# A change to a kernel

A Trainium2 kernel in raw Bass. Each change is traced through the code before it is run; then its result is given, and at the end why.

## The inputs

From the reference program:

~~~python
D_MODEL = 1024
BATCH = 1
SEQ = 512
DEPTH = 2
DEC_BATCH = 8
DEC_SEQ = 8
PAST_LEN = 1024
PAGE_SIZE = 128
LRU_WIDTH = 256
LRU_BLOCKS = 4
LRU_BW = LRU_WIDTH // LRU_BLOCKS
CONV_WIDTH = 4
LRU_C = 8.0
MLA_HEADS = 8
Q_RANK = 256
KV_RANK = 128
QK_NOPE = 64
QK_ROPE = 32
V_HEAD = 64
ROPE_THETA = 10000.0
Q_BLOCK = 128
GLA_HEADS = 4
GLA_DK = 32
GLA_DV = 64
GLA_GATE_RANK = 16
GLA_TAU = 16.0
GLA_CHUNK = 16
MLA_WIDTH = MLA_HEADS * V_HEAD
GLA_WIDTH = GLA_HEADS * GLA_DV
MIX_WIDTH = LRU_WIDTH + MLA_WIDTH + GLA_WIDTH
IN_SIZES = (LRU_WIDTH, LRU_WIDTH, Q_RANK, KV_RANK, QK_ROPE,
            GLA_HEADS * GLA_DK, GLA_HEADS * GLA_DK, GLA_WIDTH, GLA_GATE_RANK, GLA_WIDTH)
IN_COLS = sum(IN_SIZES)
N_GROUPS = 4
EXPERTS_PER_GROUP = 8
N_EXPERTS = N_GROUPS * EXPERTS_PER_GROUP
TOP_K = 2
D_EXPERT = 256
EPS = 1e-6
kernel_name = 'hymba_rglru_mla_gla_hmoe_step'
F32 = jnp.float32
~~~

The reference program's inputs, by name, type and shape:

~~~text
x_prompt: float32 [1, 512, 1024]
x_sample: float32 [8, 8, 1024]
cache_ckv: float32 [2, 80, 128, 128]
cache_kpe: float32 [2, 80, 128, 32]
page_table: int32 [8, 8]
state_conv: float32 [2, 8, 3, 256]
state_lru: float32 [2, 8, 256]
state_gla: float32 [2, 8, 4, 32, 64]
norm1_g: float32 [2, 1024]
w_in: float32 [2, 1024, 1712]
conv_w: float32 [2, 4, 256]
conv_b: float32 [2, 256]
lru_wa: float32 [2, 4, 64, 64]
lru_ba: float32 [2, 256]
lru_wi: float32 [2, 4, 64, 64]
lru_bi: float32 [2, 256]
lru_lambda: float32 [2, 256]
q_norm_g: float32 [2, 256]
w_uq: float32 [2, 256, 768]
kv_norm_g: float32 [2, 128]
w_uk: float32 [2, 128, 8, 64]
w_uv: float32 [2, 128, 8, 64]
gla_wa2: float32 [2, 16, 128]
gla_ba: float32 [2, 128]
gla_norm_g: float32 [2, 64]
out_norm_g: float32 [2, 1024]
w_out: float32 [2, 1024, 1024]
norm2_g: float32 [2, 1024]
router_wg: float32 [2, 1024, 4]
router_bg: float32 [2, 4]
router_we: float32 [2, 1024, 32]
router_be: float32 [2, 32]
w_gate: float32 [2, 32, 1024, 256]
w_up: float32 [2, 32, 1024, 256]
w_down: float32 [2, 32, 256, 1024]
final_norm_g: float32 [1024]
~~~

## The kernel

This version passes the check below. Parts that the changes do not touch are left out, as marked.

~~~python
from contextlib import ExitStack
import numpy as np
import concourse.bass as bass
from concourse import mybir
F32 = mybir.dt.float32
BF16 = mybir.dt.bfloat16
I32 = mybir.dt.int32
U32 = mybir.dt.uint32
ALU = mybir.AluOpType
ACT = mybir.ActivationFunctionType
AX_X = mybir.AxisListType.X
P = 128
DEPTH, D, SEQ, NB, NQ = 2, 1024, 512, 8, 8
NS = NB * NQ
T = SEQ + NS
TT = 5
KT = D // P
HALF = T // 2
PAGE, NPAGE = 128, 8
HEADS, NOPE, ROPE, VH = 8, 64, 32, 64
GH, GDK, GDV, CH = 4, 32, 64, 16
NCH = SEQ // CH
EXPERTS, GROUPS, EPG, DE = 32, 4, 8, 256
# ... lines 24 to 35 left out
_o = np.cumsum([0, 256, 256, 256, 128, 32, 128, 128, 256, 16, 256])
# ... lines 37 to 39 left out
Z_ORDER = [4, 5, 6, 7, 0, 1, 2, 3, 8, 9, 10, 11, 12, 13]
ATT_STEPS = HEADS * 4 + 4
STATE_STEPS = (0, 1, 2, 4, 6)
INTER_STEP = STATE_STEPS[-1] + 1
# ... lines 44 to 49 stand in the diff
def rows_of(t):
    return P if t < TT - 1 else NS
# ... lines 52 to 58 stand in the diff
V_CW, V_CB, V_BA, V_BI, V_LAM, V_QN, V_KN, V_GB, V_GN, V_ON, V_SC, V_SL = (
    0, 8, 10, 12, 14, 16, 18, 19, 20, 21, 29, 77)
V_END = 93
def constants():
    c = np.zeros((P, C_END), np.float32)
    i = np.arange(P)
    c[:, C_ID:C_ID + P] = np.eye(P)
    c[:, C_TRI:C_TRI + P] = i[:, None] < i[None, :]
    c[:, C_ONE:C_ONE + P] = 1.0
    c[:, C_BLK:C_BLK + P] = (i[:, None] // GDV) == (i[None, :] // GDV)
# ... lines 69 to 74 stand in the diff
    ang = pos[None, :] * inv[i % half][:, None]
    sign = np.where(i % ROPE < half, -1.0, 1.0)[:, None]
    co, si = np.cos(ang), np.sin(ang) * sign
    c[:, C_EVEN:C_EVEN + T] = np.concatenate([np.ones((NOPE, T)), co[0:ROPE], si[0:ROPE]])
    c[:, C_ODD:C_ODD + T] = np.concatenate([si[0:ROPE], co[0:ROPE], np.ones((NOPE, T))])
    c[:, C_SEL:C_SEL + P] = i[:, None] % ROPE == i[None, :] % ROPE
    c[:, C_IOTA:C_IOTA + P] = i[None, :]
    c[:, C_CM:C_CM + 8] = i[:, None] // CH == np.arange(8)[None, :]
    c[:, C_CM + 8:C_CM + 16] = i[:, None] // NQ == np.arange(8)[None, :]
    c[:, C_QM:C_QM + GH] = (i[:, None] // GDK == np.arange(GH)[None, :]) * GDK ** -0.5
    for k in range(2):
        c[:, C_TOK + k:C_TOK + 2 * TT:2] = i[:, None] + P * np.arange(TT)[None, :] + k * T - EMPTY
    c[:, C_HALF] = 2 * EMPTY + i // SLOTS
# ... lines 88 to 90 left out
    m = np.zeros((P, M_END), np.float32)
    m[:, M_CAUSAL:M_CAUSAL + P] = np.where(i[None, :] <= i[:, None], 0.0, NEG)
    b2, q = i // 64, i % NQ
    for p in range(4):
        kb, kk = np.arange(NS) // NQ, np.arange(NS) % NQ
        ok = (kb[None, :] == (2 * p + b2)[:, None]) & (kk[None, :] <= q[:, None])
        m[:, M_SAMPLE + p * NS:M_SAMPLE + (p + 1) * NS] = np.where(ok, 0.0, NEG)
    m[:, M_ID:M_ID + P] = np.eye(P)
# ... lines 99 to 115 left out
def psum_plan():
    keys = [("hn", t, g) for t in range(3) for g in range(2)]
    for m, h in z_steps():
# ... lines 119 to 123 left out
        if m == Z_X + 1:
            keys += [("qsum", 0), ("qsum", 1), ("kvsum", 0), ("kvsum", 1), ("kr", 0), ("kr", 1)]
            keys += [("gate", 0, k) for k in range(3)]
        if m == Z_Y + 1:
            keys += [("q", hd, h) for hd in range(HEADS) for h in range(2)]
            keys += [("gate", 1, k) for k in range(3)]
            keys += [("alpha", h) for h in range(2)]
            keys += [("kn", p) for p in range(4)]
        if m == Z_GV + 1:
            keys += [("vtok", n) for n in range(3)]
    keys += [("ktok", n) for n in range(2)]
    for s in range(ATT_STEPS):
        keys += list(attention_order(s))
        if s < 4:
            keys += [("v", s)]
        if s == 1:
            keys += [("qa", 0), ("qa", 1), ("ctok",), ("qp", 0), ("qp", 1)]
        if s in STATE_STEPS:
            keys += [("delta", STATE_STEPS.index(s))]
        if s == INTER_STEP:
            keys += [("inter", g) for g in range(3)]
        for p, at in enumerate(SAMPLE_AT):
            if s == at:
                keys += [("ss", p, k) for k in range(3)]
            if s == at + 3:
                keys += [("sp", p, k) for k in range(3)] + [("sv", p)]
            if s == at + 6:
                keys += [("svt", p)]
        if s in DP_STEPS:
            d = DP_STEPS.index(s)
            keys += [("dp", d, 0), ("dp", d, 1)]
            if d < NQ:
                keys += [("ds", d)]
        if s == GN_STEP:
            keys += [("gnorm", j, h) for j in range(2) for h in range(2)]
        if s == EARLY_STEP + 1:
# ... lines 160 to 169 stand in the diff
    place = {k: (n % 8, n // 8) for n, k in enumerate(plan)}
    assert len(place) == len(plan)
    uses = [sum(1 for b, _ in place.values() if b == k) for k in range(8)]
    with ExitStack() as ctx:
        def sb(name, shape, dt=F32):
            return ctx.enter_context(nc.sbuf_tensor(name, shape, dt))
        def sem(name):
            return ctx.enter_context(nc.semaphore(name))
        cst = sb("cst", [P, C_END])
        mask = sb("mask", [P, M_END], BF16)
        x = sb("x", [P, TT, D])
        vec = sb("vec", [P, V_END])
# ... lines 182 to 188 stand in the diff
        re = sb("re", [P, 15616])
        rf = sb("rf", [P, 5280])
        rg = sb("rg", [P, 12288])
        pages = sb("pages", [1, NB * NPAGE], I32)
        blocks = sb("blocks", [1, 128], I32)
        slots = sb("slots", [P, TABLE], U32)
        slot_now = [sb(f"slot_now{k}", [P, 1], U32) for k in range(2)]
        homes = sb("homes", [P, TABLE], U32)
        home_now = [sb(f"home_now{k}", [P, 1], U32) for k in range(2)]
        bank = [ctx.enter_context(nc.psum_tensor(f"bank{b}", [P, 512], F32)) for b in range(8)]
        ident, tri, ones, blk64 = (cst[:, k:k + P] for k in (C_ID, C_TRI, C_ONE, C_BLK))
        turn_by = [cst[:, k:k + T] for k in (C_EVEN, C_ODD)]
        sel = cst[:, C_SEL:C_SEL + P]
        iota = cst[:, C_IOTA:C_IOTA + P]
        idb = mask[:, M_ID:M_ID + P]
        def cut(region, at, *dims):
            n = int(np.prod(dims))
            v = region[:, at:at + n]
            if len(dims) == 1:
                return v
            names = "abcd"[:len(dims)]
            return v.rearrange(f"p ({' '.join(names)}) -> p {' '.join(names)}",
                               **{k: d for k, d in zip(names, dims)})
        hT = cut(ra, 0, KT, T)
        vt = cut(ra, 0, 4, HEADS * VH)
        pT = [cut(ra, 2048, 10, P), cut(ra, 3328, 10, P), cut(rf, 3900, 10, P)]
        xg = [cut(ra, 0, 512), cut(rf, 4096, 512)]
        ysb = [cut(rb, 512, 512), cut(rf, 4608, 512)]
        rows_now = wlru[:, :]
        win = cut(rb, 0, 4, KT, P)
        wout = [cut(rg, 0, KT, 512), cut(ra, 0, KT, 512)]
        xT = cut(rb, 0, 4, 2, SLOTS)
        act1 = cut(rb, 1024, P)
        act2 = cut(rb, 1280, P)
        actT = cut(rb, 1536, 2, SLOTS)
        warm = cut(rb, 1800, 1)
# ... lines 225 to 247 left out
        xs = cut(re, 12416, 2, D)
# ... lines 249 to 291 left out
        S = {n: sem(n) for n in names}
# ... lines 293 to 295 left out
        wout_in = [sem(f"wout{k}_in") for k in range(2)]
# ... lines 297 to 301 left out
        def begin(pe, L, key):
            b, n = place[key]
            if L * uses[b] + n > 0:
                pe.wait_ge(read[b], L * uses[b] + n)
            return bank[b]
        def done(ins, key):
            ins.then_inc(full[place[key][0]], 1)
        def take(eng, L, key):
            b, n = place[key]
            eng.wait_ge(full[b], L * uses[b] + n + 1)
            return bank[b]
        def give(ins, key):
            ins.then_inc(read[place[key][0]], 1)
        def after(eng, L, key):
            b, n = place[key]
            eng.wait_ge(read[b], L * uses[b] + n + 1)
        def steps(eng, name):
            count = [0]
            def link(ins):
                count[0] += 1
                ins.then_inc(S[name], 1)
                eng.wait_ge(S[name], count[0])
            return link
        halves = [slice(0, HALF), slice(HALF, T)]
        gaT = cut(re, 14592, T)
        eps_col = sm[:, 210:211]
        sums, rsums, peaks = (sm[:, k:k + 16] for k in (220, 236, 252))
        merged = [outA[:, 0, :], outA[:, 1, :]] + [outB[:, k, :] for k in range(4)] + [outC[:, 0, :], outC[:, 1, :]]
        x_in = [sem(f"x{t}_in") for t in range(TT)]
        rows_out = [sem(f"rows_out{k}") for k in range(2)]
# ... lines 332 to 338 stand in the diff
        r_gi, r_ei = (cut(rb, 380 + 40 * k, TT, 8).bitcast(U32) for k in range(2))
        r_gid, r_sum, r_two = (cut(rb, 460 + 5 * k, TT) for k in range(3))
        r_eid = cut(rb, 475, TT, 2)
        r_gone = cut(rb, 485, TT, GROUPS)
        r_diff = cut(rb, 505, TT, GROUPS + 1)
        r_any, r_rank, r_hi = (cut(rb, 530 + 160 * k, TT, EXPERTS) for k in range(3))
        r_h2, r_l2 = (cut(rb, 1010 + 10 * k, 2 * TT) for k in range(2))
        r_nb = cut(rb, 1062, EXPERTS)
        r_tot = cut(rb, 3800, TT, EXPERTS)
        r_tab = cut(rb, 1094, 100)
        r_pairs = cut(rb, 4000, 32)
        r_sel, r_prod = (cut(rb, 1200 + 320 * k, TT, 2, EXPERTS) for k in range(2))
        r_home, r_second = (cut(rb, 1200 + 160 * k, TABLE) for k in range(2))
        r_lo1 = cut(rb, 1840, 2 * TT, P)
        r_hi1 = cut(rb, 3120, 2 * TT, TABLE)
        def xs_free(eng, n, t):
            if n < 2 * DEPTH and n % 2 == 0 and t >= 2:
                take(eng, n // 2, ("hn", t - 2, 1))
            if n % 2 == 1 and n > 1:
# ... lines 358 to 369 stand in the diff
            even = eng.value_load(blocks[0:1, 66:67], min_val=0, max_val=DEPTH * (MAXBLK + 1))
            pairs = (eng.value_load(blocks[0:1, 65:66], min_val=EXPERTS, max_val=MAXBLK) + 1) >> 1
            return even, pairs
        def key_rows(eng, copy, L, p):
            bk, key = take(eng, L, ("kn", p)), ("kn", p)
            copy(kt[0:NOPE, 2 * p, :], bk[0:NOPE, :])
            give(copy(kt[NOPE:P, 2 * p + 1, :], bk[NOPE:P, :]), key)
        @block.sync
        def _(sp):
            for t in range(TT):
                src = a["x_prompt"][t * P:(t + 1) * P, :] if t < 4 else a["x_sample"]
                sp.dma_start(x[:rows_of(t), t, :], src).then_inc(x_in[t], 16)
                if t == 0:
                    sp.dma_start(gain, a["norm1_g"][0:1, :].to_broadcast([P, D])).then_inc(S["gain_in"], 16)
                if t == 1:
                    sp.dma_start(cst[:, :], a["cst"]).then_inc(S["const_in"], 16)
                    sp.dma_start(rf[:, 0:M_END], a["msk"]).then_inc(S["mask_in"], 16)
            sp.dma_start(pages[:, :], a["page_table"]).then_inc(S["mask_in"], 16)
            def load_gain(n, row):
                if n > 0:
                    sp.wait_ge(S["xs_ready"], TT * n)
                sp.dma_start(gain, row.to_broadcast([P, D])).then_inc(S["gain_in"], 16)
            for L in range(DEPTH):
# ... lines 393 to 395 left out
                for n, m in enumerate(Z_ORDER):
                    if n >= 4:
                        take(sp, L, ("z", Z_ORDER[n - 4], 1))
                    sp.dma_start(cut(rb, (n % 4) * 1024, 1024), a["win"][L, m]).then_inc(win_in[n % 4], 16)
                    if n == 4:
                        sp.dma_start(cut(re, 13568, 512), a["ukT"][L]).then_inc(S["uk_in"], 16)
                        sp.dma_start(uk, a["uk"][L]).then_inc(S["uk_in"], 16)
                        sp.dma_start(uv, a["w_uv"][L]).then_inc(S["uv_in"], 16)
                    if n == 3:
                        if L > 0:
                            sp.wait_ge(S["combined"], TT * L)
                        sp.dma_start(cut(re, 1152, 2048), a["wq"][L]).then_inc(S["wq_in"], 16)
# ... lines 408 to 410 left out
                        sp.dma_start(wrt[:, :], a["wrt"][L]).then_inc(S["router_in"], 16)
# ... lines 412 to 431 left out
                sp.dma_start(wout[0], wo_rows[:, :, 0:512]).then_inc(wout_in[0], 16)
                take(sp, L, ("pv", 3))
                sp.dma_start(wout[1], wo_rows[:, :, 512:1024]).then_inc(wout_in[1], 16)
# ... lines 435 to 440 left out
                def load_gate_up(e, s):
                    region, at = wgu_at[s]
                    sp.dma_start(cut(region, at, 4, 1024), expert_weights(e, slice(0, 4))).then_inc(wgu_in[s], 16)
# ... lines 444 to 463 stand in the diff
                if L + 1 < DEPTH:
                    load_gain(2 * L + 2, a["norm1_g"][L + 1:L + 2, :])
                else:
                    load_gain(2 * DEPTH, a["final_norm_g"].rearrange("(a d) -> a d", a=1))
                done_before = sp.value_load(blocks[0:1, 99:100], min_val=0, max_val=DEPTH * MAXBLK)
                def reload_slot(g, s):
# ... lines 470 to 472 left out
                    load_gate_up(g * RING + s, s)
                    load_down(g * RING + s, s)
# ... lines 475 to 483 left out
                for n in range(2 * TT):
                    t, k = n // 2, n % 2
                    r, at = rows_of(t), k * T + t * P
                    sp.dma_start(ygat[:r, n, :], y_rows[at:at + r, :]).then_inc(ygat_in[n], 16)
# ... lines 488 to 491 left out
            for t in range(TT):
                r = rows_of(t)
                sp.wait_ge(S["xs_ready"], TT * 2 * DEPTH + t + 1)
                dst = o["y_prompt"][t * P:(t + 1) * P, :] if t < 4 else o["y_sample"]
                sp.dma_start(dst, xs[:r, t % 2, :]).then_inc(y_out[t % 2], 16)
            sp.wait_ge(y_out[0], 48)
            sp.wait_ge(y_out[1], 32)
            for n in ("ckv_out", "kpe_out", "ctail_out", "lru_out"):
# ... lines 500 to 502 left out
        def _(pool):
            pool.wait_ge(S["mask_in"], 32)
            nc.gpsimd.tensor_copy(mask[:, :], rf[:, 0:M_END]).then_inc(S["mask_cast"], 1)
            pool.wait_ge(S["mask_cast"], 1)
            for L in range(DEPTH):
# ... lines 508 to 534 left out
                pool.dma_start(o["ckv"][L], ckvT).then_inc(S["ckv_out"], 16)
# ... lines 536 to 545 left out
                pool.dma_start(o["kpe"][L], kpeT[0:ROPE, :]).then_inc(S["kpe_out"], 16)
# ... lines 547 to 557 left out
                for n in range(4 * TT):
                    t, h = n // 4, n % 4
                    r, cm = rows_of(t), C_CM + (8 if t == TT - 1 else 0)
# ... lines 561 to 564 left out
                    nc.gpsimd.tensor_tensor(
                        gmsk[n % 8][:r, :].rearrange("p (c e) -> p c e", c=8),
                        vtok[:r, t, h * GDV:(h + 1) * GDV].unsqueeze(1).to_broadcast([r, 8, GDV]),
                        cst[:r, cm:cm + 8].unsqueeze(2).to_broadcast([r, 8, GDV]), ALU.mult) \
# ... lines 569 to 572 left out
                for d in range(1, CH):
# ... lines 574 to 580 left out
                        cumP[:, :, d:CH], cumP[:, :, 0:n], ALU.subtract)
                    if d < NQ:
                        n = NQ - d
                        last = nc.gpsimd.tensor_tensor(
# ... lines 585 to 593 stand in the diff
                def pause(cell):
                    nc.gpsimd.tensor_tensor(sm[0:1, cell:cell + 1], cst[0:1, 0:1], cst[0:1, 0:1], ALU.mult)
                def next_slots(k, block):
                    nc.gpsimd.tensor_copy(slot_now[k][:, :], slots[:, block]).then_inc(S["slot_copied"], 1)
# ... lines 598 to 638 left out
                    pause(217 + k)
        @block.scalar
        def _(act):
            link = steps(act, "scalar_steps")
# ... lines 643 to 653 stand in the diff
                    x_done(act, n, t)
                    link(fn(junk[:r, :], x[:r, t, :], ACT.Square, accum_out=sm[:r, t:t + 1]))
                    fn(sm[:r, 5 + t:6 + t], sm[:r, t:t + 1], ACT.Sqrt, scale=1.0 / D, bias=eps_col[:r]) \
                        .then_inc(S["ssq_ready"], 1)
# ... lines 658 to 663 stand in the diff
                    give(fn(dst, bk[:, 0:HALF], ACT.Ln, scale=1.0 / n, bias=eps_col), key)
                for key, dst, n, signal in what:
                    after(act, L, key)
                    fn(dst, dst, ACT.Exp, scale=-0.5).then_inc(S[signal], 1)
            xc, R, I, C, H = lru
            def gates(L, t):
# ... lines 670 to 674 left out
                for k, dst in ((0, R), (1, I)):
                    last = fn(dst[:, SEQ:].rearrange("p (b c) -> p b c", c=NQ + 1)[:, :, 1:],
                              bk[:, k * NS:(k + 1) * NS].rearrange("p (b q) -> p b q", q=NQ), ACT.Tanh,
# ... lines 678 to 692 left out
            for L in range(DEPTH):
                norm_sums(2 * L)
                for g in range(2):
                    half_out(L, "hn", TT - 1, g)
# ... lines 697 to 782 left out
                def squares(slots):
                    for n in slots:
                        fn(osq[:, n, :], merged[MERGE_ORDER[n]], ACT.Square).then_inc(S["osq_ready"], 1)
# ... lines 786 to 788 left out
                for s in range(ATT_STEPS):
# ... lines 790 to 815 left out
                    if s == 1:
                        for e in range(2):
                            bk = take(act, L, ("qa", e))
                            give(copy(qas[:, :, :].rearrange("p b (h e q) -> p e h b q", e=2, q=NQ)[:, e],
                                      bk[:, 0:4 * NS].rearrange("p (h b q) -> p h b q", b=NB, q=NQ)), ("qa", e))
                        bk = take(act, L, ("ctok",))
                        give(copy(ctok[:NS, :], bk[:NS, 0:P]), ("ctok",))
                        for e in range(2):
                            bk = take(act, L, ("qp", e))
                            give(copy(qp[:, :, :].rearrange("p b (h e q) -> p e h b q", e=2, q=NQ)[:, e],
                                      bk[:, 0:4 * NS].rearrange("p (h b q) -> p h b q", b=NB, q=NQ)), ("qp", e))
                    if s >= 10 and (s - 2) % 8 == 0:
# ... lines 828 to 831 left out
                        give(copy(spread, bk[:, :]), ("rs", p))
                    for p, at in enumerate(SAMPLE_AT):
                        if s == at + 1:
# ... lines 835 to 837 left out
                        if s == at + 3:
                            probabilities_out(p)
                        if s == at + 6:
# ... lines 841 to 847 left out
                        group_rstds(0, 2)
                act.wait_ge(S["out_b"], L + 1)
                for p in range(4):
                    after(act, L, ("pv", p))
# ... lines 852 to 859 stand in the diff
                def rows_transposed(n):
                    act.wait_ge(S["rows_turned"], n)
                    copy(xT, bank[0][:, :].rearrange("p (k h n) -> p k h n", k=4, h=2)).then_inc(S["xt_ready"], 1)
                done_before = act.value_load(blocks[0:1, 99:100], min_val=0, max_val=DEPTH * MAXBLK)
# ... lines 864 to 872 left out
        def _(dve):
            V = nc.vector
            link = steps(dve, "vector_steps")
            def norm_rows(n, tiles):
                dve.wait_ge(S["gain_in"], 16 * (n + 1))
# ... lines 878 to 884 stand in the diff
            link(V.memset(sm[:, :], 0.0))
            V.memset(eps_col, EPS).then_inc(S["final_ready"], 1)
            dve.wait_ge(S["final_ready"], 1)
            dve.wait_ge(S["const_in"], 16)
            for L in range(DEPTH):
                if L == 0:
                    norm_rows(0, range(TT))
# ... lines 892 to 1074 left out
                def inter_out(g):
                    bk, key = take(dve, L, ("inter", g)), ("inter", g)
                    n, at = (256, 256 * g) if g < 2 else (NS, SEQ)
                    give(V.tensor_copy(oacc[:, :, at:at + n], bk[:, 0:2 * n].rearrange("p (j n) -> p j n", j=2)), key)
                    after(dve, L, key)
                def chunked(v, n, at, k):
                    size, part = (CH, v[:, 0:SEQ]) if k == 0 else (NQ, v[:, SEQ:T])
# ... lines 1082 to 1145 left out
                def normed_groups(slots, ready):
                    dve.wait_ge(S["ors_ready"], 6 * L + ready)
                    for n in slots:
                        k, g = MERGE_ORDER[n], (0, 0, 2, 2, 1, 1, 1, 1)[n]
                        V.scalar_tensor_tensor(merged[k], merged[k], vec[:, V_ON + k:V_ON + k + 1], ors[:, g, :],
                                               ALU.mult, ALU.mult).then_inc(S["merged"], 1)
                products(0)
                for s in range(ATT_STEPS):
# ... lines 1154 to 1158 left out
                    if s > 0 and s % 8 == 0:
                        at = 8 * ((s // 8 - 1) % 2)
                        for w in range(s - 8, s):
                            after(dve, L, ("s", w // 4, w % 4))
                        V.reciprocal(rsums[:, at:at + 8], sums[:, at:at + 8]).then_inc(S["rs_ready"], 1)
# ... lines 1164 to 1168 left out
                    if s in STATE_STEPS:
                        states(STATE_STEPS.index(s))
                    if s + 1 in DP_STEPS[1:]:
                        products(DP_STEPS.index(s + 1))
# ... lines 1173 to 1176 left out
                    if s - 1 in DP_STEPS:
                        accumulate(DP_STEPS.index(s - 1))
                    for p, at in enumerate(SAMPLE_AT):
                        if s == at:
                            sample_max(p)
                        if s == at + 1:
                            sample_divide(p)
                        if s == at + 4:
# ... lines 1185 to 1189 left out
                    if s == GN_STEP + 1:
                        for j in range(2):
                            for h, cols in enumerate(halves):
# ... lines 1193 to 1197 left out
                        link(V.scalar_tensor_tensor(gout, gw, 1.0, gout, ALU.add, ALU.mult))
                        V.scalar_tensor_tensor(outC, gout, 0.5, oacc, ALU.mult, ALU.mult).then_inc(S["out_c"], 1)
                bk = take(dve, L, ("uvs",))
                give(V.tensor_copy(outB[:, :, SEQ:T], bk[:, 0:4 * NS].rearrange("p (j n) -> p j n", j=4)), ("uvs",))
# ... lines 1202 to 1219 stand in the diff
                bk = take(dve, L, ("logits",))
                V.tensor_tensor(r_log[:, 0:4, :], bk[:, 0:144].rearrange("p (t n) -> p t n", t=4),
                                rbias[:, :].unsqueeze(1).to_broadcast([P, 4, 36]), ALU.add)
                give(V.tensor_tensor(r_log[:NS, 4, :], bk[:NS, 144:180], rbias[:NS, :], ALU.add), ("logits",))
                after(dve, L, ("logits",))
# ... lines 1225 to 1234 left out
                for g in range(GROUPS):
                    part = r_log[:, :, GROUPS + EPG * g:GROUPS + EPG * (g + 1)]
                    link(V.tensor_tensor(r_part, part, r_gone[:, :, g:g + 1].to_broadcast([P, TT, EPG]), ALU.mult))
# ... lines 1238 to 1258 left out
                give(V.tensor_copy(r_tot, bk[:, 160:320].rearrange("p (t e) -> p t e", t=TT)), ("rank",))
# ... lines 1260 to 1337 left out
                for n in range(2 * TT):
                    t, k = n // 2, n % 2
                    r = rows_of(t)
# ... lines 1341 to 1346 left out
                    if k == 1:
                        dve.wait_ge(S["ygat_used"], 2 * TT * L + n + 1)
                        V.memset(sm[:, 205:206], 0.0).then_inc(S["combined"], 1)
                        if t > 0:
                            norm_rows(2 * L + 2, (t - 1,))
                norm_rows(2 * L + 2, (TT - 1,))
        @block.tensor
        def _(pe):
            mm, tr = nc.tensor.matmul, nc.tensor.transpose
            pe.wait_ge(S["const_in"], 16)
            pe.wait_ge(S["mask_cast"], 1)
# ... lines 1358 to 1364 stand in the diff
                            ins = tr(bk[:, k * P:k * P + r], normed(n, t)[:r, (4 * g + k) * P:(4 * g + k + 1) * P],
                                     ident[:r, :r])
                        done(ins, (kind, t, g))
            for L in range(DEPTH):
                transpose_rows(L, "hn", 2 * L, range(3))
                for t in range(3):
                    for g in range(2):
                        after(pe, L, ("hn", t, g))
                def gate_products(t):
# ... lines 1374 to 1376 left out
                    for k in range(2):
                        bk = begin(pe, L, ("gate", t, k))
                        done(mm(bk[:, :], wlru[:, (2 * k + t) * P:(2 * k + t + 1) * P], lru[0][:, 0:SEQ],
                                start=True, stop=True), ("gate", t, k))
                    bk = begin(pe, L, ("gate", t, 2))
                    for k in range(2):
                        ins = mm(bk[:, k * NS:(k + 1) * NS], wlru[:, (2 * k + t) * P:(2 * k + t + 1) * P], xcs,
                                 start=True, stop=True)
                    done(ins, ("gate", t, 2))
                for m, h in z_steps():
                    n = Z_ORDER.index(m)
                    if h == 1 and n == 0:
                        for t in range(3, TT):
                            for g in range(2):
                                after(pe, L, ("hn", t, g))
                    pe.wait_ge(win_in[n % 4], 16 * (L * WUSES[n % 4] + n // 4 + 1))
                    mrows, cols = 80 if m == Z_PE else P, halves[h]
                    bk = begin(pe, L, ("z", m, h))
                    for k in range(KT):
                        ins = mm(bk[:mrows, 0:HALF], win[:, n % 4, k, :mrows], hT[:, k, cols],
                                 start=k == 0, stop=k == KT - 1)
                    done(ins, ("z", m, h))
# ... lines 1399 to 1519 left out
                def sample_values(p):
                    for k in range(3):
                        after(pe, L, ("ss", p, k))
                    for k in range(3):
                        bk = begin(pe, L, ("sp", p, k))
                        if k < 2:
                            for j in range(4):
                                at = (4 * k + j) * P
# ... lines 1528 to 1581 left out
                for s in range(ATT_STEPS):
                    for key in attention_order(s):
                        kind, hd = key[0], key[1]
# ... lines 1585 to 1623 left out
                    for p, at in enumerate(SAMPLE_AT):
                        if s == at:
# ... lines 1626 to 1631 left out
                        if s == at + 3:
                            sample_values(p)
                        if s == at + 6:
                            sample_turn(p)
                    if s in DP_STEPS:
                        offset_sums(DP_STEPS.index(s))
# ... lines 1638 to 1644 left out
                bk = begin(pe, L, ("uvs",))
                for hd in range(HEADS):
                    ins = mm(bk[64 * (hd % 2):64 * (hd % 2) + 64, NS * (hd // 2):NS * (hd // 2 + 1)],
                             uv[:, hd * VH:(hd + 1) * VH], qas[:, :, NQ * hd:NQ * (hd + 1)], start=True, stop=True)
                done(ins, ("uvs",))
                def out_products(bk, n, t, slots):
                    r = rows_of(t)
                    for i in slots:
                        k = MERGE_ORDER[i]
                        if n == 0 and t == 0:
                            pe.wait_ge(S["merged"], 8 * L + i + 1)
# ... lines 1656 to 1685 stand in the diff
                for at, weights in ((0, tri), (TT * EXPERTS, ones)):
                    mm(bk[:, at:at + 128], weights, r_any[:, 0:4, :], start=True, stop=True)
                    ins = mm(bk[:, at + 128:at + 160], weights[:NS, :], r_any[:NS, 4, :], start=True, stop=True)
                done(ins, ("rank",))
                bk = begin(pe, L, ("table",))
                for n in range(2 * TT):
                    r = rows_of(n // 2)
                    pe.wait_ge(S["place_ready"], 2 * TT * L + n + 1)
                    ins = mm(bk[:, 0:TABLE], r_lo1[:r, n, :], r_hi1[:r, n, :], start=n == 0, stop=n == 2 * TT - 1)
                done(ins, ("table",))
                after(pe, L, ("table",))
                pe.wait_ge(S["route_ready"], L + 1)
                def rows_transpose(n):
                    pe.wait_ge(S["staged"], n)
                    for k in range(4):
                        ins = tr(bank[0][:, k * P:(k + 1) * P], rows_now[:, k * P:(k + 1) * P], ident)
# ... lines 1702 to 1704 left out
                def expert(g, s):
# ... lines 1706 to 1709 left out
                    with pe.Fori(0, count) as c:
                        pe.wait_ge(wgu_in[s], (g + loads) * 16)
                        pe.wait_ge(S["xt_ready"], ever + c + L + 1)
                        for k in range(KT):
                            for h in range(2):
                                ins = mm(bank[2][SLOTS * h:SLOTS * (h + 1), 0:DE], xT[:, k % 4, k // 4, :],
                                         wgu[s][:, k, h * DE:(h + 1) * DE], start=k == 0, stop=k == KT - 1)
# ... lines 1717 to 1719 left out
                        tr(bank[4][:, 0:P], act2, ident).then_inc(S["at_done"], 1)
# ... lines 1721 to 1736 left out
                for name in ("gu_done", "rows_turned", "at_done", "down_done"):
                    mm(bank[7][0:1, 0:1], ident[:, 0:1], ident[:, 0:1], start=True, stop=True).then_inc(S[name], 1)
# ... lines 1739 to 1745 left out
def lay_out(i):
    f = {k: np.asarray(v) for k, v in i.items()}
    cst, msk = constants()
# ... lines 1749 to 1751 left out
    down = f["w_down"].reshape(DEPTH, EXPERTS, 2, P, D).transpose(0, 1, 3, 2, 4).reshape(DEPTH, EXPERTS, P, 2 * D)
    d["w_moe"] = np.concatenate([gate_up, down], axis=3).reshape(DEPTH, EXPERTS, P, 6, D).transpose(0, 1, 3, 2, 4)
    d["w_uv"] = d["w_uv"].reshape(DEPTH, P, HEADS * VH)
    d["x_prompt"] = f["x_prompt"].reshape(SEQ, D)
    d["x_sample"] = f["x_sample"].reshape(NS, D)
    d["cst"], d["msk"] = cst, msk
    def cols(v):
        return np.moveaxis(v.reshape(DEPTH, -1, P), 1, 2)
    d["vecs"] = np.concatenate([
        cols(f["conv_w"]), cols(f["conv_b"]), cols(f["lru_ba"]), cols(f["lru_bi"]), cols(f["lru_lambda"]),
        cols(f["q_norm_g"]), cols(f["kv_norm_g"]), cols(f["gla_ba"]),
        cols(np.tile(f["gla_norm_g"], (1, 2))), cols(f["out_norm_g"]),
        cols(f["state_conv"].reshape(DEPTH, NB, 3, 2, P).transpose(0, 3, 1, 2, 4)),
        cols(f["state_lru"].reshape(DEPTH, NB, 2, P).transpose(0, 2, 1, 3)),
    ], axis=2)
    w = f["w_in"]
    pad = np.zeros((DEPTH, D, P - 2 * ROPE - 16), np.float32)
    kpe = w[..., K_PE:K_PE + ROPE]
    w = np.concatenate([
        w[..., X_LRU:C_Q + 256], w[..., C_KV:C_KV + P],
        kpe[..., 16:], kpe[..., :16], kpe, w[..., G_A:G_A + 16], pad,
        w[..., G_Q:G_V + 256], w[..., G_O:G_O + 256]], axis=2)
    d["win"] = w.reshape(DEPTH, KT, P, ZT, P).transpose(0, 3, 2, 1, 4).reshape(DEPTH, ZT, P, KT * P)
    q = f["w_uq"].reshape(DEPTH, 2, P, HEADS, NOPE + ROPE)
    pe = q[..., NOPE:]
    rot = np.concatenate([pe[..., 16:], pe[..., :16]], axis=-1)
    tiles = np.concatenate([q[..., :NOPE], pe, rot], axis=-1)
    tiles[:, :, :, 1::2] = np.concatenate([rot, pe, q[..., :NOPE]], axis=-1)[:, :, :, 1::2]
    d["wq"] = tiles.reshape(DEPTH, 2, P, HEADS * P).transpose(0, 2, 1, 3).reshape(DEPTH, P, 2048)
    d["uk"] = f["w_uk"].reshape(DEPTH, P, HEADS * NOPE)
    d["ukT"] = f["w_uk"].transpose(0, 2, 3, 1).reshape(DEPTH, 4, P, P).transpose(0, 2, 1, 3).reshape(DEPTH, P, 512)
    bd = np.zeros((DEPTH, P, 2, 2, P), np.float32)
    for g, name in enumerate(("lru_wa", "lru_wi")):
        for n in range(4):
            r = slice(64 * (n % 2), 64 * (n % 2) + 64)
# ... lines 1787 to 1793 stand in the diff
    d["page_table"] = f["page_table"].reshape(1, NB * NPAGE)
    d["state_gla"] = f["state_gla"].transpose(0, 2, 3, 1, 4).reshape(DEPTH, P, NB, GDV)
    return {k: np.ascontiguousarray(d[k]) for k in _INS}
def hand_back(r):
    y, ckv, kpe = r["y_prompt"].reshape(1, SEQ, D), r["ckv"].transpose(0, 2, 1), r["kpe"].transpose(0, 2, 1)
    conv = r["conv"].transpose(0, 3, 2, 1).reshape(DEPTH, 27, 256)
    lru = r["lru"].transpose(0, 3, 2, 1).reshape(DEPTH, 9, 256)
    return (
        y, r["y_sample"].reshape(NB, NQ, D),
        ckv[:, None, :SEQ], kpe[:, None, :SEQ],
        ckv[:, SEQ:].reshape(DEPTH, NB, NQ, P), kpe[:, SEQ:].reshape(DEPTH, NB, NQ, ROPE),
        conv[:, None, :3], conv[:, 3:].reshape(DEPTH, NB, 3, 256),
        lru[:, None, 0], lru[:, 1:],
        r["gla_p"].reshape(DEPTH, 1, GH, GDK, GDV),
        r["gla_s"].reshape(DEPTH, GH, GDK, NB, GDV).transpose(0, 3, 1, 2, 4),
    )
def kernel(**inputs):
# ... lines 1811 to 1814 left out
    a = {n: nc.dram_tensor(f"in_{n}", v.shape, mybir.dt.from_np(v.dtype), kind="ExternalInput").ap()
         for n, v in arrays.items()}
    o = {n: nc.dram_tensor(f"out_{n}", s, F32, kind="ExternalOutput").ap() for n, s in _OUTS.items()}
# ... lines 1818 to 1820 left out
~~~

## The check

Each version is built for the chip and then run in the instruction-level simulator with its race detector on. The run must end, and the outputs must be finite and agree with the reference within bounds. A version can fail by a data race, a semaphore race, a deadlock, NaN or inf, wrong values, a read of memory that it has not written, or a refusal by the build. The simulator fills memory that was never written with NaN and refuses most reads of bytes that still belong to an earlier tile.

## Change 1, to the kernel above

~~~diff
--- before.py
+++ after.py
@@ -44,6 +44,7 @@
 DP_STEPS = [INTER_STEP + 1 + d + d // 12 for d in range(CH)]
 SAMPLE_AT = (14, 19, 24, 29)
 EARLY_STEP = 30
+ROWS_ORDER = (4, 0, 1, 2, 3)
 MERGE_ORDER = (0, 1, 6, 7, 2, 3, 4, 5)
 NORM_GROUPS = {0: (0, 2, 256), 2: (2, 4, 256), 1: (4, 8, 512)}
 GN_STEP = DP_STEPS[-1] + 2
@@ -52,7 +53,8 @@
 C_ID, C_TRI, C_ONE, C_BLK, C_BM = 0, 128, 256, 384, 512
 C_EVEN, C_ODD, C_IOTA, C_CM, C_QM, C_TOK, C_RST = 768, 1344, 1920, 2048, 2064, 2068, 2078
 C_HALF = 2078 + T
-C_SEL = C_HALF + 1
+C_PAIR = C_HALF + 1
+C_SEL = C_PAIR + 36
 C_END = C_SEL + P
 M_CAUSAL, M_SAMPLE, M_ID = 0, 128, 384
 M_END = 512
@@ -69,6 +71,7 @@
     for j in range(2):
         head = 2 * j + i // GDV
         c[:, C_BM + j * P:C_BM + (j + 1) * P] = (i[:, None] // GDK == head[None, :]) * GDK ** -0.5
+    c[:, C_PAIR:C_PAIR + 36] = i[:, None] % 64 == np.arange(36)[None, :]
     pos = np.concatenate([np.arange(SEQ), np.tile(PAGE * NPAGE + np.arange(NQ), NB)]).astype(np.float32)
     half = ROPE // 2
     inv = (np.float32(10000.0) ** (-np.arange(half, dtype=np.float32) / half)).astype(np.float32)
@@ -160,10 +163,10 @@
             keys += [("osum", g, h) for g in (0, 2) for h in range(2)]
     keys += [("uvs",)] + [("wo", 0, t) for t in range(3)]
     keys += [("osum", 1, h) for h in range(2)]
-    keys += [("wo", 0, t) for t in range(3, TT)] + [("wo", 1, t) for t in range(TT)]
-    keys += [("hm", t, g) for t in range(2) for g in range(2)] + [("logits",)]
-    keys += [("hm", t, g) for t in range(2, TT) for g in range(2)]
-    keys += [("rank",), ("table",)]
+    keys += [("wo", 0, 3), ("wos",)]
+    for n, t in enumerate(ROWS_ORDER[:4]):
+        keys += [("wo", 1, n), ("hm", t, 0), ("hm", t, 1)]
+    keys += [("lt", 0), ("hm", 3, 0), ("hm", 3, 1), ("lt", 1), ("logits",), ("rank",), ("table",)]
     return keys
 def hybrid_step(nc, a, o):
     plan = psum_plan()
@@ -182,7 +185,7 @@
         sm = sb("sm", [P, 268])
         wlru = sb("wlru", [P, 4 * P])
         wa2 = sb("wa2", [P, P])
-        wrt = sb("wrt", [P, KT * 36])
+        wrt = sb("wrt", [P, KT * 64])
         rbias = sb("rbias", [P, 36])
         ra = sb("ra", [P, 4608])
         rb = sb("rb", [P, 4096])
@@ -332,7 +335,9 @@
         y_out = [sem(f"y_out{k}") for k in range(2)]
         ygat_in = [sem(f"ygat_in{k}") for k in range(2 * TT)]
         WUSES = [sum(1 for n in range(ZT) if n % 4 == k) for k in range(4)]
-        xs2 = [xs[:, 0, :], xs[:, 1, :], cut(rf, 0, D), cut(rf, 3510, D), cut(rf, 1206, D)]
+        xs2 = [xs[:, 0, :], xs[:, 1, :], cut(rf, 0, D), cut(rf, 3510, D), cut(re, 3072, D)]
+        hmT = [cut(re, 0, KT, 3 * P), cut(rb, 2048, KT, P + NS)]
+        lgT = cut(rb, 1200, T)
         acc = [0]
         r_log = cut(rb, 0, TT, 36)
         r_g, r_g8, r_e, r_e8, r_part = (cut(rb, 180 + 40 * k, TT, 8) for k in range(5))
@@ -358,12 +363,25 @@
                 eng.wait_ge(rows_out[t % 2], 16 * (n // 2) * (3 if t % 2 == 0 else 2))
             if n == 2 * DEPTH and t >= 2:
                 eng.wait_ge(y_out[t % 2], 16 * (t // 2))
+        def tiles(n):
+            return ROWS_ORDER if n % 2 == 1 else range(TT)
+        def turn(n, t):
+            return TT * n + (ROWS_ORDER.index(t) if n % 2 == 1 else t) + 1
+        def turned(kind, t, g):
+            r = rows_of(t)
+            if kind == "hn":
+                return hT[:, 4 * g:4 * g + 4, t * P:t * P + r]
+            at = t * P if t < 3 else (t - 3) * P
+            return hmT[t // 3][:, 4 * g:4 * g + 4, at:at + r]
         def normed(n, t):
             return xs2[t] if n % 2 == 1 else xs[:, t % 2, :]
         def x_done(eng, n, t):
             if n % 2 == 1:
-                after(eng, n // 2, ("wo", 0, t))
-                after(eng, n // 2, ("wo", 1, t))
+                if t == TT - 1:
+                    after(eng, n // 2, ("wos",))
+                else:
+                    after(eng, n // 2, ("wo", 0, t))
+                    after(eng, n // 2, ("wo", 1, t))
             elif n > 0:
                 eng.wait_ge(S["combined"], TT * (n // 2 - 1) + t + 1)
         def block_counts(eng):
@@ -444,20 +462,22 @@
                 def load_down(e, s):
                     region, at = wdn_at[s]
                     sp.dma_start(cut(region, at, 2, 1024), expert_weights(e, slice(4, 6))).then_inc(wdn_in[s], 16)
-                take(sp, L, ("wo", 0, TT - 1))
-                load_gate_up(0, 0)
-                load_down(0, 0)
-                take(sp, L, ("wo", 1, TT - 1))
-                for s in range(1, 4):
+                take(sp, L, ("wos",))
+                for s in range(2):
                     load_gate_up(s, s)
                     load_down(s, s)
+                take(sp, L, ("wo", 1, 3))
+                load_gate_up(3, 3)
+                load_down(3, 3)
+                load_gate_up(5, 5)
                 sp.wait_ge(rows_out[0], 48 * (L + 1))
+                take(sp, L, ("lt", 0))
+                load_gate_up(2, 2)
+                load_down(2, 2)
                 sp.wait_ge(rows_out[1], 32 * (L + 1))
-                take(sp, L, ("hm", TT - 1, 1))
+                take(sp, L, ("hm", 3, 1))
                 load_gate_up(4, 4)
                 load_down(4, 4)
-                take(sp, L, ("logits",))
-                load_gate_up(5, 5)
                 sp.wait_ge(S["route_ready"], L + 1)
                 take(sp, L, ("table",))
                 load_down(5, 5)
@@ -585,9 +605,9 @@
                             gdiff[:, d % 2, SEQ:SEQ + NB * n].rearrange("p (c n) -> p c n", n=n),
                             cumS[:, :, d:NQ], cumS[:, :, 0:n], ALU.subtract)
                     last.then_inc(S["diff_ready"], 1)
-                for t in range(TT):
+                for t in tiles(2 * L + 1):
                     r = rows_of(t)
-                    pool.wait_ge(S["xs_ready"], TT * (2 * L + 1) + t + 1)
+                    pool.wait_ge(S["xs_ready"], turn(2 * L + 1, t))
                     pool.dma_start(h_rows[t * P:t * P + r, :], xs2[t][:r, :]).then_inc(rows_out[t % 2], 16)
                 pool.wait_ge(rows_out[0], 48 * (L + 1))
                 pool.wait_ge(rows_out[1], 32 * (L + 1))
@@ -643,11 +663,11 @@
             copy, fn = nc.scalar.copy, nc.scalar.activation
             def half_out(L, kind, t, g=0):
                 bk, r = take(act, L, (kind, t, g)), rows_of(t)
-                give(copy(hT[:, 4 * g:4 * g + 4, t * P:t * P + r],
+                give(copy(turned(kind, t, g),
                           bk[:, :].rearrange("p (k n) -> p k n", k=4)[:, :, 0:r]), (kind, t, g))
             def norm_sums(n):
                 junk = cut(rb, 0, D) if n % 2 == 1 else cut(rg, 0, D)
-                for t in range(TT):
+                for t in tiles(n):
                     r = rows_of(t)
                     if n == 0:
                         act.wait_ge(x_in[t], 16)
@@ -658,6 +678,10 @@
                     if n % 2 == 0 and n < 2 * DEPTH and t >= 1:
                         half_out(n // 2, "hn", t - 1)
                         half_out(n // 2, "hn", t - 1, 1)
+                    if n % 2 == 1 and t < 3:
+                        half_out(n // 2, "hm", ROWS_ORDER[t])
+                    if n % 2 == 1 and t == 2:
+                        half_out(n // 2, "hm", 2)
             def rstds(L, *what):
                 for key, dst, n, signal in what:
                     bk = take(act, L, key)
@@ -852,8 +876,11 @@
                 squares(range(4, 8))
                 group_rstds(1)
                 norm_sums(2 * L + 1)
-                for t in range(TT):
-                    half_out(L, "hm", t)
+                bk = take(act, L, ("lt", 0))
+                give(copy(lgT[:, 0:3 * P], bk[:, 0:3 * P]), ("lt", 0))
+                half_out(L, "hm", 3)
+                bk = take(act, L, ("lt", 1))
+                give(copy(lgT[:, 3 * P:T], bk[:, 0:P + NS]), ("lt", 1))
                 act.wait_ge(S["sel_exp"], L + 1)
                 fn(r_diff, r_diff, ACT.Exp).then_inc(S["sel_exp_done"], 1)
                 act.wait_ge(S["route_ready"], L + 1)
@@ -878,7 +905,7 @@
                 for t in tiles:
                     r = rows_of(t)
                     xs_free(dve, n, t)
-                    dve.wait_ge(S["ssq_ready"], TT * n + t + 1)
+                    dve.wait_ge(S["ssq_ready"], turn(n, t))
                     link(V.reciprocal(sm[:r, 5 + t:6 + t], sm[:r, 5 + t:6 + t]))
                     V.scalar_tensor_tensor(normed(n, t)[:r, :], x[:r, t, :], sm[:r, 5 + t:6 + t], gain[:r, :],
                                            ALU.mult, ALU.mult).then_inc(S["xs_ready"], 1)
@@ -1202,18 +1229,32 @@
                 after(dve, L, ("uvs",))
                 V.tensor_copy(sm[:, 202:203], sm[:, 190:191]).then_inc(S["out_b"], 1)
                 normed_groups(range(4, 8), 6)
+                def add_rows(n, t):
+                    key = ("wo", n, t)
+                    bk, half = take(dve, L, key), x[:, t, 512 * n:512 * n + 512]
+                    give(V.tensor_tensor(half, half, bk[:, :], ALU.add), key)
+                def half_out(t):
+                    bk, r = take(dve, L, ("hm", t, 1)), rows_of(t)
+                    give(V.tensor_copy(turned("hm", t, 1), bk[:, :].rearrange("p (k n) -> p k n", k=4)[:, :, 0:r]),
+                         ("hm", t, 1))
+                for t in range(4):
+                    add_rows(0, t)
+                bk = take(dve, L, ("wos",))
                 for n in range(2):
-                    for t in range(TT):
-                        bk, r, key = take(dve, L, ("wo", n, t)), rows_of(t), ("wo", n, t)
-                        half = x[:r, t, 512 * n:512 * n + 512]
-                        give(V.tensor_tensor(half, half, bk[:r, :], ALU.add), key)
-                        if n == 1 and t > 0:
-                            norm_rows(2 * L + 1, (t - 1,))
-                norm_rows(2 * L + 1, (TT - 1,))
-                for t in range(TT):
-                    bk, r = take(dve, L, ("hm", t, 1)), rows_of(t)
-                    give(V.tensor_copy(hT[:, 4:8, t * P:t * P + r],
-                                       bk[:, :].rearrange("p (k n) -> p k n", k=4)[:, :, 0:r]), ("hm", t, 1))
+                    half = x[:NS, 4, 512 * n:512 * n + 512]
+                    ins = V.tensor_tensor(half, half, bk[NS * n:NS * (n + 1), :], ALU.add)
+                give(ins, ("wos",))
+                dve.wait_ge(S["ckv_out"], 16 * (L + 1))
+                dve.wait_ge(S["kpe_out"], 16 * (L + 1))
+                for n, t in enumerate(ROWS_ORDER[:4]):
+                    norm_rows(2 * L + 1, (t,))
+                    if n > 0:
+                        half_out(ROWS_ORDER[n - 1])
+                    if n == 3:
+                        half_out(2)
+                    add_rows(1, n)
+                norm_rows(2 * L + 1, (3,))
+                half_out(3)
                 link(V.memset(rb[:, 0:1200], 0.0))
                 link(V.memset(r_g, -3.0e38))
                 dve.wait_ge(S["router_in"], 32 * (L + 1))
@@ -1358,7 +1399,7 @@
             def transpose_rows(L, kind, n, tiles):
                 for t in tiles:
                     r = rows_of(t)
-                    pe.wait_ge(S["xs_ready"], TT * n + t + 1)
+                    pe.wait_ge(S["xs_ready"], turn(n, t))
                     for g in range(2):
                         bk = begin(pe, L, (kind, t, g))
                         for k in range(4):
@@ -1656,30 +1697,56 @@
                         ins = mm(bk[:r, :], merged[k][:, t * P:t * P + r], wout[n][:, k, :],
                                  start=i == 0, stop=i == 7)
                     return ins
+                def router_products(part):
+                    n = 3 * P if part == 0 else P + NS
+                    bk = begin(pe, L, ("lt", part))
+                    for k in range(KT):
+                        at = 64 * (k % 2)
+                        ins = mm(bk[at:at + 64, 0:n], wrt[:, 64 * k:64 * k + 64], hmT[part][:, k, :],
+                                 start=k < 2, stop=k >= KT - 2)
+                    done(ins, ("lt", part))
                 pe.wait_ge(wout_in[0], 16 * (L + 1))
                 begun = []
-                for t in range(TT):
+                for t in range(4):
                     if t == 3:
                         group_sums(1)
                     begun.append(begin(pe, L, ("wo", 0, t)))
                     out_products(begun[t], 0, t, range(0, 4))
-                for t in range(TT):
+                for t in range(4):
                     done(out_products(begun[t], 0, t, range(4, 8)), ("wo", 0, t))
                 pe.wait_ge(wout_in[1], 16 * (L + 1))
-                for t in range(TT):
-                    done(out_products(begin(pe, L, ("wo", 1, t)), 1, t, range(8)), ("wo", 1, t))
-                transpose_rows(L, "hm", 2 * L + 1, (0, 1))
+                bk = begin(pe, L, ("wos",))
+                for i, k in enumerate(MERGE_ORDER):
+                    for n in range(2):
+                        ins = mm(bk[NS * n:NS * (n + 1), :], merged[k][:, SEQ:T], wout[n][:, k, :],
+                                 start=i == 0, stop=i == 7)
+                done(ins, ("wos",))
                 pe.wait_ge(S["router_in"], 32 * (L + 1))
+                for n, t in enumerate(ROWS_ORDER[:4]):
+                    bk = begin(pe, L, ("wo", 1, n))
+                    if n == 3:
+                        out_products(bk, 1, n, range(5))
+                        transpose_rows(L, "hm", 2 * L + 1, (t,))
+                        done(out_products(bk, 1, n, range(5, 8)), ("wo", 1, n))
+                    else:
+                        done(out_products(bk, 1, n, range(8)), ("wo", 1, n))
+                        transpose_rows(L, "hm", 2 * L + 1, (t,))
+                for t in range(3):
+                    for g in range(2):
+                        after(pe, L, ("hm", t, g))
+                router_products(0)
+                transpose_rows(L, "hm", 2 * L + 1, (3,))
+                for t in (4, 3):
+                    for g in range(2):
+                        after(pe, L, ("hm", t, g))
+                router_products(1)
                 logits = begin(pe, L, ("logits",))
-                for t in range(TT):
-                    r = rows_of(t)
-                    after(pe, L, ("hm", t, 0))
-                    after(pe, L, ("hm", t, 1))
-                    for k in range(KT):
-                        ins = mm(logits[:r, 36 * t:36 * t + 36], hT[:, k, t * P:t * P + r], wrt[:, 36 * k:36 * k + 36],
-                                 start=k == 0, stop=k == KT - 1)
-                    if t + 2 < TT:
-                        transpose_rows(L, "hm", 2 * L + 1, (t + 2,))
+                for part in range(2):
+                    after(pe, L, ("lt", part))
+                    for t in range(3 * part, min(3 * part + 3, TT)):
+                        r = rows_of(t)
+                        ins = mm(logits[:r, 36 * t:36 * t + 36], lgT[:, t * P:t * P + r],
+                                 cst[:, C_PAIR:C_PAIR + 36], start=True, stop=True)
                 done(ins, ("logits",))
                 pe.wait_ge(S["sel_ready"], L + 1)
                 bk = begin(pe, L, ("rank",))
@@ -1787,7 +1854,8 @@
             bd[:, r, g, n // 2, r] = f[name][:, n]
     d["wlru"] = bd.reshape(DEPTH, P, 512)
     wr = np.concatenate([f["router_wg"], f["router_we"]], axis=2)
-    d["wrt"] = wr.reshape(DEPTH, KT, P, 36).transpose(0, 2, 1, 3).reshape(DEPTH, P, KT * 36)
+    wr = np.pad(wr, ((0, 0), (0, 0), (0, 28)))
+    d["wrt"] = wr.reshape(DEPTH, KT, P, 64).transpose(0, 2, 1, 3).reshape(DEPTH, P, KT * 64)
     d["rbias"] = np.concatenate([f["router_bg"], f["router_be"]], axis=1)
     d["cache"] = np.concatenate([f["cache_ckv"], f["cache_ckv"].transpose(0, 1, 3, 2)], axis=3)
     d["cache_kpe"] = f["cache_kpe"].transpose(0, 1, 3, 2)
~~~

### Trace

1. Hunks in order.
   - `ROWS_ORDER`, `C_PAIR` (36 columns of `cst`) and its fill.
   - The PSUM plan tail: `("wo",0,4)` and `("wo",1,4)` become one `("wos",)`, the `hm` keys interleave with `wo 1`, and `lt 0/1` are new.
   - `wrt` widens to 512 columns.
   - `xs2[4]` moves from `rf` 1206 to `re` 3072..4096. New: `hmT` (`re` 0..3072, `rb` 2048..3584) and `lgT` (`rb` 1200..1776).
   - Helpers `tiles`, `turn`, `turned`; `x_done` for tile 4.
   - SP: expert prefetch gates.
   - Pool: order of the `h_rows` stores.
   - ACT: `half_out`, `norm_sums`, the `lt` copies.
   - DVE: adds, norms, half copies, two output waits.
   - PE: `wos`, interleaved transposes, router products, logits.
   - Host: `wrt` padded to 64 per k.

2. Plan against PE order. Put `uvs` at position u. Then wo00..02 are u+1..3, osum1 u+4,5, wo03 u+6, wos u+7, wo10 u+8, hm4 u+9,10, wo11 u+11, hm0 u+12,13, wo12 u+14, hm1 u+15,16, wo13 u+17, hm2 u+18,19, lt0 u+20, hm3 u+21,22, lt1 u+23, logits u+24, rank u+25, table u+26. PE begins them in exactly this order. At n==3, `out_products(bk, 1, n, range(5))` leaves wo13 open while hm2 goes to the next two banks. `full` is per bank, so finishing wo13 after hm2 disturbs no count.

3. Can the bank waits close a cycle? Each key needs the reader of the key eight earlier: wo10 needs uvs, hm4 needs wo00 and wo01, wo11 needs wo02, hm0 needs osum1, wo12 needs wo03, hm1 needs wos and wo10, wo13 needs hm(4,0), hm2 needs hm(4,1) and wo11, lt0 needs hm(0,0), hm3 needs hm(0,1) and wo12, lt1 and logits need hm1, rank needs wo13.

   DVE: adds wo00..03, wos, norm 4, add wo10, norm 0, half 4, add wo11, norm 1, half 0, add wo12, norm 2, half 1, half 2, add wo13, norm 3, half 3.

   ACT: sum 4, sum 0, half 4, sum 1, half 0, sum 2, half 1, half 2, sum 3, lt0, half 3, lt1.

4. First trip. ACT sum 4 waits only `("wos",)`. DVE norm 4 waits `turn(n,4)` = TT*n+1. PE transposes 4 after wo10, with `xs_ready` at the same value. Sum 0 needs wo10 added, which DVE does right after norm 4.

   Middle trip, n=3. Sum 2 needs wo12 added. Norm 2 needs `ssq_ready` TT*n+4, given before ACT blocks in half 1. PE needs hm(4,0) given by ACT, which followed sum 0. PE transposes 2 before closing wo13, and DVE takes hm(2,1) before wo13. No cycle.

   Last trip. Sum 3 needs wo13 added; DVE has then passed half 2. PE's lt0 needs hm0..2 both halves, all given earlier. Norm 3 releases the transpose of 3; ACT takes lt0 first, and PE produces it first. Closed.

5. Does ACT miss a half? With tile 4 first, `t < 3` is false, so nothing is copied there. t=0 gives ROWS_ORDER[0]=4, t=1 gives 0, t=2 gives 1 and then 2, and `half_out(L, "hm", 3)` follows. All five g=0 halves are covered. DVE covers g=1 with 4, 0, 1, 2, 3.

6. `wos`. Each n writes 64 partitions at start 0 or 64 and 512 fp32 columns, which is one bank. Both groups start with `start=i == 0`, but they lie in different quadrants. The Trainium skill's PSUM page limits the clear to the written quadrants, so neither group loses its sum. The DVE add reads x at partition 0 and PSUM at 64. Only one input is SBUF, so the quadrant hang does not apply. `give(ins, ...)` sits on the second add, with the first ahead of it on a strict FIFO engine.

7. Router arithmetic. k even accumulates in partitions 0..63 and k odd in 64..127; `start=k < 2` starts each once. N is 384 or 192. Columns 36..63 of each weight block are zero padding, so all 128 partitions of `lgT` are finite. `i % 64 == j` with j<36 adds rows j and j+64, which is the full sum. Tile 4 sits in `hmT[1]` at 128..192 and therefore in `lgT` at 512..576, matching `t * P`. Logits outputs are single start/stop matmuls in distinct columns, so clearing bits does no harm.

8. Ordering of the new buffers. `hmT[0]` is read after `after(pe, L, ("hm", t, g))` for t 0..2, and `hmT[1]` after 4 and 3. `lgT` is read after `after(pe, L, ("lt", part))`. DVE's `memset(rb[:, 0:1200])` ends where `lgT` begins. It overlaps ACT's junk at `rb` 0..1024, closed by the `ssq_ready` wait of norm 3. `r_sel` at 1200 and `r_lo1` at 1840 come after `take(dve, L, ("logits",))`, which follows every read of `lgT` and `hmT[1]`.

9. Who still reads `re` 0..4096 when xs2[4] and `hmT[0]` are written? `wq` at 1152..3200 feeds PE work issued before wos, and DVE has taken wos. The ckv and kpe stores are DMAs; DVE now waits `ckv_out` and `kpe_out` at 16*(L+1), one DMA each per layer, both issued by Pool before its h_rows stores. ACT's writes to `hmT` follow those waits through `xs_ready` and the transpose. Other tenants of `re`, and some of those of `rb` 2048..3584, are in lines left out.

10. Prefetch. `rg` is 12288 = 2 * 6144, which fits two slots. `wout[0]` in `rg` is last read by wos, and slots 0 and 1 load after wos is full. Does slot 1 cover `merged`, which wo1 still reads? `wgu_at` and `outA` are left out, so this cannot be checked. Slot 5's gate/up moves from after logits to after wo13, which suits `ra`, where `wout[1]` ends at wo13 and `hT` no longer carries hm. Slot 2 waits for `rows_out[0]` (covering stored tile 4) and lt0 (covering `hmT[0]`). Slot 4 waits for `rows_out[1]` and hm(3,1), covering xs2[3] in `rf`. The gates match the moved buffers.

11. Pool stores wait `turn(...)` in the same order. `rows_out` totals stay 48 and 32 per layer. Names: `norm_rows` and `transpose_rows` shadow `tiles` with their parameter but call only `turn`, which does not use `tiles`. No printed line still uses `("wo",1,4)`.

12. Space, in floats: cst 2819, mask 256, x 5120, vec 93, sm 268, wlru 512, wa2 128, wrt 512, rbias 36, regions 41888, pages and blocks 192. That is 51824. The two tables add at most about 140, since `r_hi1` at 3120 must end by `r_tot` at 3800. The total is about 207,860 bytes against about 212,800, so it fits. The DRAM `wrt` shape follows the host pad.

13. Weighing. Counts, bank order, arithmetic and legality all close. The riskiest new access is the write of xs2[4] and `hmT[0]` into `re`, closed by `dve.wait_ge(S["ckv_out"], 16 * (L + 1))` with its kpe twin and the wos take. What remains is a possible race over unseen region tenants, slot 1 against `merged` above all. The forecast is a pass.

Verdict before the run: it passes the check (chance of passing: 77 in 100).

### Result

The version passed the check. It also gave the right result on a Trainium2 chip.

## Why change 1 passed

A near version failed with a data race:

~~~text
PsumBankConflict: PSUM bank conflict (core 0): PE WRITE(bank6) and the earlier PE WRITE(bank6) both use PSUM bank 6, partitions 0-31, and nothing orders them: the earlier instruction is PE instruction #1091 and engine PE is only synchronized with PE instructions through #1082. PSUM collision: two Tensor Engine matmuls from different row tiles (stationary operands at SBUF partitions 0 and 64, tiling mode 64x128) write the same PSUM bank quadrant (partitions 0-127 and 0-127) without ordering. The PE array runs different row tiles of one tiling mode concurrently; on trn2 this is NRT error 1004 (PSUM_COLLISION) at 4 or more fp32 columns per matmul and silently wrong sums at 1-2 columns.
[cut]
~~~

From that version to this one:

~~~diff
--- before.py
+++ after.py
@@ -54,5 +54,6 @@
 C_EVEN, C_ODD, C_IOTA, C_CM, C_QM, C_TOK, C_RST = 768, 1344, 1920, 2048, 2064, 2068, 2078
 C_HALF = 2078 + T
-C_SEL = C_HALF + 1
+C_PAIR = C_HALF + 1
+C_SEL = C_PAIR + 36
 C_END = C_SEL + P
 M_CAUSAL, M_SAMPLE, M_ID = 0, 128, 384
@@ -71,4 +72,5 @@
         head = 2 * j + i // GDV
         c[:, C_BM + j * P:C_BM + (j + 1) * P] = (i[:, None] // GDK == head[None, :]) * GDK ** -0.5
+    c[:, C_PAIR:C_PAIR + 36] = i[:, None] % 64 == np.arange(36)[None, :]
     pos = np.concatenate([np.arange(SEQ), np.tile(PAGE * NPAGE + np.arange(NQ), NB)]).astype(np.float32)
     half = ROPE // 2
@@ -184,5 +186,5 @@
         wlru = sb("wlru", [P, 4 * P])
         wa2 = sb("wa2", [P, P])
-        wrt = sb("wrt", [P, KT * 36])
+        wrt = sb("wrt", [P, KT * 64])
         rbias = sb("rbias", [P, 36])
         ra = sb("ra", [P, 4608])
@@ -876,10 +878,8 @@
                 norm_sums(2 * L + 1)
                 bk = take(act, L, ("lt", 0))
-                copy(lgT[0:36, 0:3 * P], bk[0:36, 0:3 * P])
-                give(copy(lgT[64:100, 0:3 * P], bk[64:100, 0:3 * P]), ("lt", 0))
+                give(copy(lgT[:, 0:3 * P], bk[:, 0:3 * P]), ("lt", 0))
                 half_out(L, "hm", 3)
                 bk = take(act, L, ("lt", 1))
-                copy(lgT[0:36, 3 * P:T], bk[0:36, 0:P + NS])
-                give(copy(lgT[64:100, 3 * P:T], bk[64:100, 0:P + NS]), ("lt", 1))
+                give(copy(lgT[:, 3 * P:T], bk[:, 0:P + NS]), ("lt", 1))
                 act.wait_ge(S["sel_exp"], L + 1)
                 fn(r_diff, r_diff, ACT.Exp).then_inc(S["sel_exp_done"], 1)
@@ -1703,5 +1703,5 @@
                     for k in range(KT):
                         at = 64 * (k % 2)
-                        ins = mm(bk[at:at + 36, 0:n], wrt[:, 36 * k:36 * k + 36], hmT[part][:, k, :],
+                        ins = mm(bk[at:at + 64, 0:n], wrt[:, 64 * k:64 * k + 64], hmT[part][:, k, :],
                                  start=k < 2, stop=k >= KT - 2)
                     done(ins, ("lt", part))
@@ -1746,7 +1746,6 @@
                     for t in range(3 * part, min(3 * part + 3, TT)):
                         r = rows_of(t)
-                        for h in range(2):
-                            ins = mm(logits[:r, 36 * t:36 * t + 36], lgT[64 * h:64 * h + 36, t * P:t * P + r],
-                                     ident[64 * h:64 * h + 36, 64 * h:64 * h + 36], start=h == 0, stop=h == 1)
+                        ins = mm(logits[:r, 36 * t:36 * t + 36], lgT[:, t * P:t * P + r],
+                                 cst[:, C_PAIR:C_PAIR + 36], start=True, stop=True)
                 done(ins, ("logits",))
                 pe.wait_ge(S["sel_ready"], L + 1)
@@ -1856,5 +1855,6 @@
     d["wlru"] = bd.reshape(DEPTH, P, 512)
     wr = np.concatenate([f["router_wg"], f["router_we"]], axis=2)
-    d["wrt"] = wr.reshape(DEPTH, KT, P, 36).transpose(0, 2, 1, 3).reshape(DEPTH, P, KT * 36)
+    wr = np.pad(wr, ((0, 0), (0, 0), (0, 28)))
+    d["wrt"] = wr.reshape(DEPTH, KT, P, 64).transpose(0, 2, 1, 3).reshape(DEPTH, P, KT * 64)
     d["rbias"] = np.concatenate([f["router_bg"], f["router_be"]], axis=1)
     d["cache"] = np.concatenate([f["cache_ckv"], f["cache_ckv"].transpose(0, 1, 3, 2)], axis=3)
~~~

The easiest place to break was the join of the even-k and odd-k router sums, kept on partitions 0 to 63 and 64 to 127 of `lgT`. This version joins them in one matmul over all 128 partitions: `lgT[:, t * P:t * P + r]` against `cst[:, C_PAIR:C_PAIR + 36]`, with `start=True, stop=True`.

The near version used two matmuls per tile, with `lgT[64 * h:64 * h + 36, ...]` as stationary operand, into the same `logits` columns. Its message gives stationary operands at SBUF partitions 0 and 64, tiling mode 64x128, and both writes on partitions 0-127 of bank 6. Among the lines that differ, only these matmuls have a stationary operand starting at partition 64, and the version without them passed. The message names no buffer; the exact pair is likely h=0 and h=1 of a 128-row tile. The deciding rule is in the message and in the Trainium skill's PSUM page: different row tiles of one tiling mode may not write one bank quadrant unordered, and queue order alone does not help.

The full-height read needs finite rows 36 to 63 and 100 to 127. The zero padding to 64 columns, `bk[at:at + 64, 0:n]` and the whole-height `copy` write them. Without these, stale rows would be multiplied by zero, which does not cancel a NaN (not run). The kernel before the change contracted 128 partitions of `hT` in each logits matmul, so no row tile arose there.

The trace in hindsight. The forecast was right. Step 7 came closest to the deciding point: it shows that `i % 64 == j` adds rows j and j+64 and that padding keeps all 128 rows finite. It never asked whether two PE row tiles share a bank. Its bit-clearing argument and step 6's quadrant argument do not test that, though the full 128-partition operands close it. Recounted and holding: the plan from u to u+26, the waits eight keys back, turn(n,2) = TT*n+4, and 51824 floats. Step 10's slot regions and step 9's other tenants of `re` and `rb` rested on left-out lines; the pass leaves no race found there by the simulator's detector. The space estimate of step 12 is settled by the build.

To carry over. When a change splits a contraction over partition halves and joins them again in PSUM, check each matmul's stationary start partition and height: two row tiles of one tiling mode into one bank quadrant collide despite queue order. If one full-height matmul joins them, check that every padding row was written and is finite.
